# A change to a kernel

A Trainium2 kernel in Tile. Each change is traced through the code before it is run; then its result is given, and at the end why.

## The inputs

From the reference program:

~~~python
D_MODEL = 1024
BATCH = 1
SEQ = 2048
DEPTH = 1
G_GROUPS = 8
G_WIDTH = 512
G_HEAD = G_WIDTH // G_GROUPS
CHUNK = 128
R_WIDTH = 512
R_HEAD = 64
R_HEADS = R_WIDTH // R_HEAD
DECAY_LORA = 32
AAA_LORA = 32
GATE_LORA = 96
D_FF = 4 * D_MODEL
ALPHA = (2.0 * DEPTH) ** 0.25
BETA = (8.0 * DEPTH) ** -0.25
LN_EPS = 1e-5
GN_EPS = 64e-5
R_SHIFT_COLS = 3 * R_WIDTH + DECAY_LORA + AAA_LORA + GATE_LORA
IN_COLS = 2 * G_WIDTH + R_SHIFT_COLS + 2 * D_MODEL
kernel_name = 'hybrid_gmlp_rwkv7_deepnorm_adaln'
_first_inputs = setup_inputs
~~~

The reference program's inputs, by name, type and shape:

~~~text
x: float32 [1, 2048, 1024]
c: float32 [1, 1024]
w_ada: float32 [1, 1024, 6144]
b_ada: float32 [1, 6144]
w_in: float32 [1, 1024, 4768]
b_in: float32 [1, 4768]
g_ln_v: float32 [1, 512]
b_ln_v: float32 [1, 512]
w_spatial: float32 [1, 8, 128, 128]
b_spatial: float32 [1, 8, 128]
mu_shift: float32 [1, 1696]
w0: float32 [1, 512]
w_decay_up: float32 [1, 32, 512]
a0: float32 [1, 512]
w_aaa_up: float32 [1, 32, 512]
w_gate_up: float32 [1, 96, 512]
k_k: float32 [1, 512]
k_a: float32 [1, 512]
r_k: float32 [1, 8, 64]
gn_gain: float32 [1, 512]
gn_bias: float32 [1, 512]
w_branch_a: float32 [1, 512, 1024]
w_branch_b: float32 [1, 512, 1024]
w_out: float32 [1, 1024, 1024]
b_out: float32 [1, 1024]
ln1_g: float32 [1, 1024]
ln1_b: float32 [1, 1024]
w_ff1: float32 [1, 1024, 4096]
b_ff1: float32 [1, 4096]
w_ff2: float32 [1, 4096, 1024]
b_ff2: float32 [1, 1024]
ln2_g: float32 [1, 1024]
ln2_b: float32 [1, 1024]
~~~

## The kernel

This version passes the check below. Parts that the changes do not touch are left out, as marked.

~~~python
from contextlib import ExitStack
from itertools import chain
import concourse.bass as bass
import concourse.tile as tile
from concourse import mybir
from concourse.masks import make_identity
F32 = mybir.dt.float32
F32R = mybir.dt.float32r
AF = mybir.ActivationFunctionType
ALU = mybir.AluOpType
AX = mybir.AxisListType
PSUM = bass.MemoryType.PSUM
DRAM = bass.MemoryType.DRAM
P = 128
D = 1024
S = 2048
KT = D // P
TB = 512
NB = S // TB
HB = 128
C = 64
NC = HB // C
GW = 512
RW = 512
NP = 4
DFF = 4096
LN_EPS = 1e-5
GN_EPS = 64e-5
ALPHA = 2.0 ** 0.25
WB = 3
HC = 4
ORDERED = {mybir.EngineType.PE}
# ... lines 33 to 37 left out
Y_L = 6
Y_INV = 2.5
Y_T = 12
Y_C = 2
Y_G = 8
Y_A1 = 2
Y_A2 = 3
# ... lines 45 to 48 left out
Y_O = 1
Y_M = 8
# ... lines 51 to 53 left out
Y_ML = 1
Y_LN = 7
Y_H = 6
Y_Z2 = 7
Y_Z = 4
Y_T1 = 2
Y_L2 = 3
LA = 1
NF = 2
NL = 4
S_H = 'a'
S_H2 = 'v'
S_F = 'a'
KAPPA = 0.6065306597126334
FW = C + 96 + 6 * P
VCOLS = {}
# ... lines 70 to 79 left out
NV = _n
class Body:
    def __init__(self, tc, A, out, dbg=None, nblocks=NB):
        self.tc, self.nc, self.A, self.out = tc, tc.nc, A, out
        self.dbg = dbg or {}
        self.nblocks = nblocks
        with ExitStack() as ctx:
            self.ctx = ctx
            self.main()
    def pool(self, ctx, name, bufs=1, **kw):
        return ctx.enter_context(self.tc.tile_pool(name=name, bufs=bufs, **kw))
    def dump(self, key, ap):
        if key in self.dbg:
            self.nc.sync.dma_start(out=self.dbg[key], in_=ap)
    def main(self):
        nc, ctx = self.nc, self.ctx
        self.const = self.pool(ctx, "const")
        self.wp = self.pool(ctx, "wp")
        self.work = self.pool(ctx, "work")
        self.zp = self.pool(ctx, "zp")
        self.xp = self.pool(ctx, "xp")
        self.spill = {}
        self.ps = self.pool(ctx, "ps", space=PSUM)
        self.dr = self.pool(ctx, "dr", bufs=2, space=DRAM)
        with self.tc.manual_schedule(engines=ORDERED):
            self.run()
    def run(self):
# ... lines 107 to 112 left out
        right.close()
        self.rp = self.pool(self.right, "r0", side="right", reuse_waits="tile")
        def fill():
            yield from self.proj_rwkv(0)
            yield from self.uv(0)
            if nb > 1:
                yield from self.gates(0, then=lambda j: self.load_h_part(1, j))
                yield from self.proj_rwkv(1)
                yield from self.uv(1)
                yield from self.gates(1)
            else:
                yield from self.gates(0)
# ... lines 125 to 127 left out
        for b in range(nb):
# ... lines 129 to 143 left out
            if not last:
                self.rp = self.pool(self.right, f"r{b + 1}", side="right", reuse_waits="tile")
                bg = chain(self.rwkv(b + 1), self.merge_load(b + 1))
            if more:
# ... lines 148 to 170 left out
    def go(self, gen):
        for _ in gen:
            pass
    lat = 1.0
    def weave(self, gen, bg, drain=True):
        due = 0.0
        for _ in gen:
            due -= 1.0
            while due <= 0.0:
                w = next(bg, None)
                if w is None:
                    due = 1e9
                else:
                    due += w * self.lat
        if drain:
            self.go(bg)
    def vec(self, name, i=0, w=1):
        o, _ = VCOLS[name]
        return self.vecs[:, o + i:o + i + w]
    def setup(self):
        nc, A, const = self.nc, self.A, self.const
        self.vecs = const.tile([P, NV], F32, name="vecs")
        nc.sync.dma_start(out=self.vecs, in_=A["vecs"])
        self.ident = const.tile([P, P], F32, name="ident")
        make_identity(nc, self.ident)
        strict_incl = const.tile([P, 2, C], F32, name="mask_e")
        incl_strict = const.tile([P, 2, C], F32, name="mask_o")
# ... lines 198 to 206 left out
        self.scanmask = const.tile([P, HB], F32, name="scanmask")
        nc.vector.memset(self.scanmask, 1.0)
        nc.vector.memset(self.scanmask.rearrange("p (c t) -> p c t", t=C)[:, :, 0:1], 0.0)
        self.neghalf = const.tile([P, 32], F32, name="neghalf")
        nc.gpsimd.memset(self.neghalf, -0.5)
        self.unit0 = const.tile([P, 8, 32], F32, name="unit0")
# ... lines 213 to 218 left out
        self.ind = const.tile([P, 2], F32, name="ind")
# ... lines 220 to 222 left out
        self.hones = const.tile([P, P], F32, name="hones")
        nc.gpsimd.memset(self.hones, 0.0)
        for half in (0, 1):
            r = slice(half * C, half * C + C)
            nc.gpsimd.memset(self.hones[r, r], 1.0)
        self.hv = const.tile([P, 16 + 4 * 6], F32, name="hv")
# ... lines 229 to 232 left out
        nc.vector.tensor_scalar(hb[:, 24:28], self.vec("k_k", 0, 4), -1.0, None, op0=ALU.mult)
        nc.vector.tensor_scalar(hb[:, 28:32], self.vec("k_k", 0, 4), 0.5, None, op0=ALU.mult)
        nc.vector.tensor_scalar(hb[:, 32:36], self.vec("k_a", 0, 4), 0.5, None, op0=ALU.mult)
        nc.vector.tensor_scalar(hb[:, 36:40], self.vec("k_a", 0, 4), -0.5, 1.0, op0=ALU.mult, op1=ALU.add)
        self.b_gate_h, self.w0_h, self.a0_h = hb[:, 0:16], hb[:, 16:20], hb[:, 20:24]
        self.kk_n, self.kk_h, self.ka_h, self.ka_c = hb[:, 24:28], hb[:, 28:32], hb[:, 32:36], hb[:, 36:40]
        self.mix = const.tile([P, 2, 14], F32, name="mix")
# ... lines 240 to 243 left out
        self.carry = const.tile([P, 14], F32, name="carry")
        nc.vector.memset(self.carry, 0.0)
        self.Sc = [const.tile([P, NP, C], F32, name=f"Sc{i}") for i in range(2)]
# ... lines 247 to 249 left out
        self.mod = const.tile([P, 48], F32, name="mod")
        self.sc1p = const.tile([P, 8], F32, name="sc1p")
        self.first_tiles()
        self.lora = const.tile([P, 2, RW], F32R, name="lora")
        lr = self.sp.tile([P, 2, RW], F32, name="lraw", tag="lraw")
        for i in range(4):
            nc.sync.dma_start(out=lr[i * 32:i * 32 + 32], in_=A["lora"])
        nc.scalar.copy(out=self.lora, in_=lr)
        nc.vector.tensor_sub(lr[C:], lr[C:], self.lora[C:].bitcast(F32))
        nc.scalar.copy(out=self.lora[C:], in_=lr[C:])
        self.gup = const.tile([96, RW], F32, name="gup")
        nc.sync.dma_start(out=self.gup, in_=A["w_gate_up"])
    def spatial_bias(self, wsT, spB, ones):
        nc, A = self.nc, self.A
        rs = self.ps.tile([P, 4, P], F32, name="rs", tag="mm", bufs=4)
        for g in range(8):
            r = slice((g % 2) * C, (g % 2) * C + C)
            nc.tensor.matmul(rs[r, g // 2], lhsT=ones, rhs=wsT[:, g], start=True, stop=True)
        for dt in range(4):
            nc.vector.scalar_tensor_tensor(spB[:, dt], rs[:, dt], self.vec("b_ln_v", dt), spB[:, dt],
                                           op0=ALU.mult, op1=ALU.add)
        self.spBd = self.dr.tile([P, 4, P], F32, name="spBd", tag="spBd", bufs=1)
        nc.gpsimd.dma_start(out=self.spBd, in_=spB)
    def first_tiles(self):
# ... lines 274 to 278 left out
        pss = [self.ps.tile([P, TB], F32, name=f"first{o}", tag="mm" if o % 2 else "rw", bufs=4) for o in range(8)]
        for k in range(KT):
            self.mods([k, 8 + k], sp, 8)
            nc.vector.tensor_scalar(self.sc1p[:, k:k + 1], self.mod[:, 8 + k:9 + k], 1.0, None, op0=ALU.add)
            if k % 2 == 0:
                xr = self.wp.tile([P, 2, TB], F32, name="xraw", tag="raw", bufs=3)
                nc.sync.dma_start(out=xr, in_=A["xT"][0, k // 2])
            raw = sp.tile([P, FW], F32, name="fraw", tag="fraw", bufs=3)
            nc.sync.dma_start(out=raw, in_=A["w_first"][k])
            wh, wl = (sp.tile([P, FW], F32R, name=f"first{x}", tag=f"first{x}", bufs=3) for x in "hl")
# ... lines 289 to 293 left out
    def setup2(self):
        nc, const = self.nc, self.const
        yield Y_M0
        for n in range(16, 16 + M1):
            self.mods([n])
            yield Y_M
        g = const.tile([P, 2, 8], F32, name="gvec")
        nc.vector.tensor_scalar(g[:, 0], self.mod[:, 16:24], 0.5, None, op0=ALU.mult)
        nc.vector.tensor_mul(g[:, 1], self.mod[:, 16:24], self.vec("b_out", 0, 8))
        self.gdram = self.dr.tile([2, KT, P], F32, name="gdram", tag="gdram", bufs=1)
        nc.sync.dma_start(out=self.gdram.rearrange("a k p -> p a k"), in_=g, allow_slow_non_contiguous=True)
    def setup3(self):
        nc, const = self.nc, self.const
# ... lines 307 to 309 left out
        sc2p = const.tile([P, 8], F32, name="sc2p")
        nc.vector.tensor_scalar(sc2p, self.mod[:, 32:40], 1.0, None, op0=ALU.add)
        f = const.tile([P, 4, 8], F32, name="lnf")
        nc.vector.tensor_mul(f[:, 0], sc2p, self.vec("ln1_g", 0, 8))
        nc.vector.tensor_mul(f[:, 1], sc2p, self.vec("ln1_b", 0, 8))
        nc.vector.tensor_add(f[:, 1], f[:, 1], self.mod[:, 24:32])
        nc.vector.tensor_scalar(f[:, 2], self.vec("ln1_g", 0, 8), ALPHA, None, op0=ALU.mult)
        nc.vector.tensor_mul(f[:, 3], self.mod[:, 40:48], self.vec("b_ff2", 0, 8))
        nc.vector.scalar_tensor_tensor(f[:, 3], self.vec("ln1_b", 0, 8), ALPHA, f[:, 3], op0=ALU.mult, op1=ALU.add)
        self.lnf = f
    def load_silu(self, pool):
        nc = self.nc
        self.siluB = pool.tile([P, D], F32, name="siluB")
        nc.sync.dma_start(out=self.siluB, in_=self.A["c"].partition_broadcast(P))
        t = self.wp.tile([P, D], F32, name="sig", tag="raw", bufs=3)
        nc.scalar.activation(t, self.siluB, AF.Tanh, scale=0.5)
        nc.vector.scalar_tensor_tensor(self.siluB, t, 1.0, self.siluB, op0=ALU.add, op1=ALU.mult)
    def load_ws(self, wsT):
        nc = self.nc
        nc.sync.dma_start(out=wsT, in_=self.A["wsT"])
        nc.gpsimd.affine_select(out=wsT, in_=wsT, pattern=[[0, 8], [1, P]], base=0,
                                channel_multiplier=-1, compare_op=ALU.is_ge, fill=0.0)
    def mods(self, tiles, pool=None, bufs=3):
        nc = self.nc
        for n in tiles:
            w = (pool or self.wp).tile([P, D], F32, name="wada", tag="raw", bufs=bufs)
            nc.sync.dma_start(out=w, in_=self.A["w_ada"][n])
            nc.vector.scalar_tensor_tensor(w, w, 0.5, self.siluB, op0=ALU.mult, op1=ALU.mult,
                                           accum_out=self.mod[:, n:n + 1])
            nc.vector.tensor_add(self.mod[:, n:n + 1], self.mod[:, n:n + 1], self.vec("b_ada", n))
    def split(self, src, hi, lo, eng=None):
        nc = self.nc
        if eng == "v":
            nc.vector.tensor_copy(out=hi, in_=src)
        else:
            nc.scalar.copy(out=hi, in_=src)
        nc.vector.tensor_sub(lo, src, hi.bitcast(F32))
    def order(self):
        A, nb = self.A, self.nblocks
        def proj(b):
            if b:
                yield A["w_xwa"], KT * C
                yield A["w_xg"], KT * 96
            for p in range(0 if b else 2, NP):
                for j in range(3):
                    yield A["w_rkv"][4 * j + p], D
        def uv():
            for name in ("w_v", "w_u"):
                for n in range(4):
                    yield A[name][n], D
        def gates():
            for n in range(16):
                yield A["w_gate"][n], D
# ... lines 363 to 365 left out
        for b in range(nb):
# ... lines 367 to 377 left out
            for q in range(nq):
                for n in range(max(NF, q * HC + (q > 0)), min((q + 1) * HC + 1, nq * HC)):
                    yield A["w_ff1"][n], D
                for _ in range(2 if b == nb - 1 and q == nq - 1 else 1):
                    for n in range(HC):
                        yield A["w_ff2"][q, n], D
    def weights(self, n=D):
        while len(self.ahead) <= LA:
            w = next(self.todo, None)
            if w is None:
                break
            self.ahead.append((w[1], self.fetch(*w)))
        m, w = self.ahead.pop(0)
        assert m == n
        return w
    def fetch(self, src, n=D, pool=None):
        raw = self.wp.tile([P, D], F32, name="wraw", tag="raw", bufs=3)
        self.nc.sync.dma_start(out=raw[:, :n], in_=src)
        hi, lo = [(pool or self.wp).tile([P, D], F32R, name=t, tag=t, bufs=2 if pool else WB) for t in ("whi", "wlo")]
        self.split(raw[:, :n], hi[:, :n], lo[:, :n])
        return hi, lo
    def mm3(self, ps, wh, wl, xh, xl, start, stop):
        nc = self.nc
        nc.tensor.matmul(ps, lhsT=wh, rhs=xh, start=start, stop=False)
        nc.tensor.matmul(ps, lhsT=wh, rhs=xl, start=False, stop=False)
        nc.tensor.matmul(ps, lhsT=wl, rhs=xh, start=False, stop=stop)
    def fm(self, xs, m=P, kt=KT, koff=0, each=None):
        hi, lo = self.weights(kt * m)
        ps = self.ps.tile([P, TB], F32, name="fm_ps", tag="mm", bufs=4)
        for k in range(kt):
            self.mm3(ps[:m], hi[:, k * m:(k + 1) * m], lo[:, k * m:(k + 1) * m],
                     xs[0][koff + k], xs[1][koff + k], k == 0, k == kt - 1)
            if k % 2:
                if each:
                    each(k // 2)
                yield
        return ps[:m]
    def rsqrt(self, out, var, eps, scale=1.0):
        nc = self.nc
        nc.vector.tensor_scalar(out, var, scale, eps, op0=ALU.mult, op1=ALU.add)
        nc.gpsimd.tensor_tensor(out=out, in0=out, in1=self.neghalf[:out.shape[0], :out.shape[1]], op=ALU.pow)
    def xtiles(self):
        return tuple([self.xp.tile([P, TB], F32R, name=f"x{n}{k}", tag=f"x{n}{k}") for k in range(KT)] for n in "hl")
    def load_h(self, b):
        for j in range(4):
            self.load_h_part(b, j)
            yield Y_H
    def load_h_part(self, b, j):
        nc = self.nc
        if j == 0:
            self.h_of, self.hT = b, ([], [])
        raw = self.wp.tile([P, 2, TB], F32, name="xraw", tag="raw", bufs=3)
        nc.sync.dma_start(out=raw, in_=self.A["xT"][b, j])
        for kk in range(2):
            k = 2 * j + kk
            for n, ts in zip("hl", self.hT):
                ts.append(self.xp.tile([P, TB], F32R, name=f"x{n}{k}", tag=f"x{n}{k}"))
            self.load_h_tile(raw[:, kk], k, self.hT[0][k], self.hT[1][k])
    def load_h_tile(self, x, k, hi, lo):
        t = self.work.tile([P, TB], F32, name="ht", tag="t2", bufs=3)
        self.nc.scalar.activation(t, x, AF.Identity, scale=self.sc1p[:, k:k + 1], bias=self.mod[:, k:k + 1])
        self.split(t, hi, lo, S_H)
    def shift_mix(self, ps, m, name, i, c, out):
        nc = self.nc
        mu, nm, nb = self.vec("mu_" + name, i)[:m], self.mix[:m, 0, c:c + 1], self.mix[:m, 1, c:c + 1]
        zr = self.work.tile([P, TB + 1], F32, name="zraw", tag="zraw", bufs=2)[:m]
        nc.gpsimd.tensor_copy(out=zr[:, 0:1], in_=self.carry[:m, c:c + 1])
        nc.scalar.activation(zr[:, 1:], ps, AF.Identity, bias=self.vec("b_" + name, i)[:m])
        nc.gpsimd.tensor_copy(out=self.carry[:m, c:c + 1], in_=zr[:, TB:TB + 1])
        nc.scalar.activation(out, ps, AF.Identity, scale=nm, bias=nb)
        nc.vector.scalar_tensor_tensor(out, zr[:, 0:TB], mu, out, op0=ALU.mult, op1=ALU.add)
    def proj_rwkv(self, b):
        nc, A = self.nc, self.A
        if self.h_of != b:
            self.go(self.load_h(b))
        xwa = self.work.tile([C, TB], F32, name="xwa", tag="t2", bufs=3)
        pp = self.pre[0] if b == 0 else (yield from self.fm(self.hT, m=C))
        self.shift_mix(pp, C, "xwa", 0, 12, xwa)
        nc.scalar.activation(xwa[0:32], xwa[0:32], AF.Tanh)
        xg = self.work.tile([96, TB], F32, name="xg", tag="t2", bufs=3)
        pp = self.pre[1] if b == 0 else (yield from self.fm(self.hT, m=96))
        self.shift_mix(pp, 96, "xg", 0, 13, xg)
        nc.scalar.activation(xg, xg, AF.Tanh, scale=0.5)
        nc.vector.tensor_scalar(xg, xg, 0.5, 0.5, op0=ALU.mult, op1=ALU.add)
        xd = self.dr.tile([TB // HB, 96, HB], F32, name="xd", tag="xd", bufs=2)
        xs = self.dr.tile([TB // HB, 2, C, HB], F32, name="xs", tag="xs", bufs=2)
        parts = [self.work.tile([C, TB], F32R, name=f"xwa{n}", tag="t2", bufs=3) for n in range(2)]
        self.split(xwa, *parts)
        for n in range(2):
            nc.sync.dma_start(out=xs[:, n].rearrange("h p t -> p h t"), in_=parts[n].bitcast(F32).rearrange("p (h t) -> p h t", t=HB))
        nc.sync.dma_start(out=xd.rearrange("h p t -> p h t"), in_=xg.rearrange("p (h t) -> p h t", t=HB))
        zd = [self.dr.tile([TB // HB, P, 3, HB], F32, name=f"zd{p}", tag=f"zd{p}", bufs=2) for p in range(NP)]
        self.spill["z", b] = (xd, xs, zd)
        for p in range(NP):
            for j in range(3):
                i = 4 * j + p
                t = self.work.tile([P, TB], F32, name="zmix", tag="t2", bufs=3)
                pp = self.pre[2 + 3 * p + j] if b == 0 and p < 2 else (yield from self.fm(self.hT))
                self.shift_mix(pp, P, "rkv", i, i, t)
                nc.sync.dma_start(out=zd[p][:, :, j].rearrange("h p t -> p h t"),
                                    in_=t.rearrange("p (h t) -> p h t", t=HB))
    def rwkv(self, b):
        self.spill["yb", b] = self.dr.tile([P, NP, TB], F32, name="ybd", tag="ybd", bufs=2)
        nh = TB // HB
        q = [{} for _ in range(nh)]
        self.lat = (LAT0, LAT1, LAT2, LAT3)[b]
# ... lines 484 to 492 left out
    def rwkv_a(self, b, h, q):
        nc, rp, ps = self.nc, self.rp, self.ps
        work = rp
        ts = slice(h * HB, h * HB + HB)
        E, O = slice(0, C), slice(C, P)
        half = (E, O)
        ch = lambda ap: ap.rearrange("p (c t) -> p c t", t=C)
        G = [rp.tile([P, NP, NC, P], F32, name=f"G{i}", tag=f"G{i}", bufs=2) for i in range(2)]
        AB = rp.tile([P, NP, NC, P], F32, name="AB", tag="AB", bufs=2)
        BK = rp.tile([P, NP, NC, P], F32, name="BK", tag="BK", bufs=2)
        PC = rp.tile([P, NC, NP], F32, name="PC", tag="PC", bufs=2)
        ksq = rp.tile([P, NP, HB], F32, name="ksq", tag="ksq", bufs=1)
        if b == h == 0:
            yield Y_Z
        xd, xs, zd = self.spill["z", b]
        xwa = rp.tile([P, 2, HB], F32R, name="xwa", tag="xwa", bufs=1)
        for i in range(4):
            nc.sync.dma_start(out=xwa[i * 32:i * 32 + 32].bitcast(F32),
                              in_=xs[h, i % 2].rearrange("(a p) t -> p a t", a=2))
        xg = rp.tile([96, HB], F32, name="xg", tag="xg", bufs=2)
        nc.sync.dma_start(out=xg, in_=xd[h])
        zq = rp.tile([P, NP, 3, HB], F32, name="zq", tag="zq", bufs=2)
        if b or h:
            for p in range(NP):
                nc.sync.dma_start(out=zq[:, p], in_=zd[p][h])
        pst = lambda shape, name: ps.tile(shape, F32, name=name, tag="rw", bufs=4)
        ca, cr = (0, C), (C, 0)
        w1 = lambda name, bufs=1: rp.tile([P, HB], F32, name=name, tag=name, bufs=bufs)
        def first(p):
            fs = slice(p * P, p * P + P)
            if b == h == 0:
                nc.sync.dma_start(out=zq[:, p], in_=zd[p][h])
            zr, zk, zv = (zq[:, p, j] for j in range(3))
            ua = pst([P, 2, HB], "ua")
            for i in range(2):
                nc.tensor.matmul(ua[:, i], lhsT=self.lora[:, i, fs], rhs=xwa[:, i], start=True, stop=True)
            sg = w1("sg")
            nc.scalar.activation(sg, ua[:, 0], AF.Tanh, scale=0.5, bias=self.w0_h[:, p:p + 1])
            at = w1("at")
            nc.scalar.activation(at, ua[:, 1], AF.Tanh, scale=0.5, bias=self.a0_h[:, p:p + 1])
            nc.vector.tensor_scalar(sg, sg, 1.0, None, op0=ALU.add)
            cum = w1("cum")
            nc.vector.tensor_tensor_scan(cum, self.scanmask, sg, 0.0, op0=ALU.mult, op1=ALU.add)
            pt = rp.tile([P, NC, C + 1], F32, name="pt", tag="pt", bufs=2)
            nc.gpsimd.memset(pt[:, :, 0:1], 1.0)
            nc.scalar.activation(pt[:, :, 1:], ch(cum), AF.Exp, scale=-0.5 * KAPPA)
            pinv = w1("pinv")
            nc.scalar.activation(pinv, cum, AF.Exp, scale=0.5 * KAPPA)
            nc.gpsimd.tensor_copy(out=PC[:, :, p], in_=pt[:, :, C])
            kp = w1("kp", 2)
            nc.vector.tensor_scalar(kp, at, self.ka_h[:, p:p + 1], self.ka_c[:, p:p + 1], op0=ALU.mult, op1=ALU.add)
            nc.vector.tensor_mul(kp, kp, zk)
            t1 = w1("t1")
            nc.vector.scalar_tensor_tensor(t1, at, 1.0, pinv, op0=ALU.add, op1=ALU.mult)
            bk = rp.tile([P, NC, P], F32, name="bk", tag="bk", bufs=2)
            for i, r in enumerate(half):
                nc.vector.scalar_tensor_tensor(G[i][r, p, :, ca[i]:ca[i] + C], ch(zk)[r], self.kk_n[r, p:p + 1],
                                               pt[r, :, 0:C], op0=ALU.mult, op1=ALU.mult)
                nc.vector.tensor_mul(G[i][r, p, :, cr[i]:cr[i] + C], ch(zr)[r], pt[r, :, 1:])
                nc.vector.scalar_tensor_tensor(bk[r, :, ca[i]:ca[i] + C], ch(zk)[r], self.kk_h[r, p:p + 1],
                                               ch(t1)[r], op0=ALU.mult, op1=ALU.mult)
                nc.vector.tensor_mul(bk[r, :, cr[i]:cr[i] + C], ch(kp)[r], ch(pinv)[r])
            nc.scalar.activation(ksq[:, p], zk, AF.Square, scale=self.vec("k_k", p))
            nc.vector.scalar_tensor_tensor(kp, kp, self.vec("r_k", p), zr, op0=ALU.mult, op1=ALU.mult)
            return bk, kp
        def second(p, bk, kp):
            zr, zk, zv = (zq[:, p, j] for j in range(3))
            s0, s1 = pst([P, 3, P], "s0"), pst([P, 4, P], "s1")
            for c in range(NC):
                for i, sc in enumerate((s0, s1)):
                    nc.tensor.matmul(sc[:, c], lhsT=bk[half[i], c], rhs=G[i][half[i], p, c], start=True, stop=True)
            nc.tensor.matmul(s0[:, NC], lhsT=self.hones, rhs=kp, start=True, stop=True)
            for c in range(NC):
                nc.tensor.transpose(s1[:, NC + c], bk[:, c], self.ident)
            for i, sc in enumerate((s0, s1)):
                m = self.mask[i].rearrange("p a t -> p (a t)")[:, None, :].to_broadcast([P, NC, P])
                o = half[1 - i]
                nc.vector.tensor_mul(AB[half[i], p], sc[half[i], 0:NC], m[half[i]])
                nc.vector.tensor_mul(G[i][o, p], sc[o, 0:NC], m[o])
            nc.vector.tensor_mul(zk, s0[:, NC], zv)
            nc.scalar.copy(out=BK[:, p], in_=s1[:, NC:])
        pend = None
        for p in range(NP + 1):
            nxt = first(p) if p < NP else None
            yield Y_A1
            if pend:
                second(p - 1, *pend)
            pend = nxt
            yield Y_Z2 if b == h == 0 and 0 < p < NP - 1 else Y_A2
        ssp = pst([2, NP, HB], "ssp")
        nc.tensor.matmul(ssp, lhsT=self.ind, rhs=ksq, start=True, stop=True)
        ssq = work.tile([2, NP, HB], F32, name="ssq", tag="ssq", bufs=1)
        nc.scalar.copy(out=ssq, in_=ssp)
        U = NP * NC
        ld = self.dr.tile([4, U, 33, 32], F32, name="ld", tag="ld")
        for i in range(2):
            for f in range(2):
                fr = slice(f * 32, f * 32 + 32)
                nc.sync.dma_start(out=ld[2 * i + f, :, 32].rearrange("u t -> () u t"),
                                  in_=ssq[i:i + 1].rearrange("i p (c t) -> i (p c) t", t=C)[:, :, fr])
                nc.sync.dma_start(out=ld[2 * i + f, :, 0:32].rearrange("u s t -> s u t"),
                                  in_=AB[half[i]].rearrange("s p c t -> s (p c) t")[fr, :, ca[i] + f * 32:ca[i] + f * 32 + 32])
        q.update(ld=ld, G=G, AB=AB, BK=BK, PC=PC, zq=zq, xg=xg)
        yield Y_A3
    def rwkv_b(self, q):
        nc, rp, ps = self.nc, self.rp, self.ps
        work = rp
        pst = lambda shape, name: ps.tile(shape, F32, name=name, tag="rw", bufs=4)
        ca = (0, C)
        ld, AB = q["ld"], q["AB"]
        U = NP * NC
        L = work.tile([P, 33, 32], F32, name="L", tag="L", bufs=1)
# ... lines 605 to 607 left out
        L = L[:, 0:32]
# ... lines 609 to 613 left out
        T = work.tile([P, 8, 32], F32, name="T", tag="T", bufs=1)
        nc.vector.tensor_mul(T, self.unit0, rn[:, None, :].to_broadcast([P, 8, 32]))
        for t in range(1, 32):
            n, w = (t - 1) // 4 + 1, (t + 1 if t % 4 else t)
            tmp = work.tile([P, 8, 32], F32, name="tmp", tag="tmp", bufs=1)
            nc.vector.tensor_mul(tmp[:, :n, :w], T[:, :n, :w], L[:, :w, t][:, None, :].to_broadcast([P, n, w]))
            nc.vector.tensor_reduce(T[:, :n, t:t + 1], tmp[:, :n, :w], axis=AX.X, op=ALU.add)
            if t % 4 == 3:
                yield Y_INV
        td = self.dr.tile([4 * U, 32, 32], F32, name="td", tag="td")
        nc.sync.dma_start(out=td.rearrange("n (i q) t -> q n i t", q=4), in_=T)
        U16 = U
        TT = rp.tile([P, U16, C], F32, name="TT", tag="TT", bufs=2)
        for i in range(2):
            for f in range(2):
                r = slice(i * C + f * 32, i * C + f * 32 + 32)
                n = (2 * i + f) * U
                nc.sync.dma_start(out=TT[r, :, f * 32:f * 32 + 32], in_=td[n:n + U].rearrange("u j t -> j u t"))
            nc.gpsimd.memset(TT[i * C + 32:i * C + C, :, 0:32], 0.0)
        yield Y_T
        T11 = rp.tile([P, U16, 32], F32, name="T11", tag="tmp", bufs=1)
        zps = pst([P, U16, 32], "zps")
        Zs = rp.tile([P, U16, 32], F32, name="Zs", tag="T", bufs=1)
        tps = pst([P, U16, 32], "tps")
        qd = [(slice(i * C, i * C + 32), slice(i * C + 32, i * C + C)) for i in range(2)]
        for i, (lo, hi) in enumerate(qd):
            nc.vector.transpose(out=T11[lo].rearrange("p u t -> p (u t)"), in_=TT[lo, :, 0:32])
        yield Y_V1
        for u in range(U16):
            for i, (lo, hi) in enumerate(qd):
                nc.tensor.matmul(zps[hi, u], lhsT=AB[lo, u // NC, u % NC, ca[i] + 32:ca[i] + 64], rhs=T11[lo, u],
                                 start=True, stop=True)
        for i, (lo, hi) in enumerate(qd):
            (nc.scalar.copy if i else nc.vector.tensor_copy)(out=Zs[hi], in_=zps[hi])
        yield Y_V2
        for u in range(U16):
            for i, (lo, hi) in enumerate(qd):
                nc.tensor.matmul(tps[lo, u], lhsT=Zs[hi, u], rhs=TT[hi, u, 32:64], start=True, stop=True)
        for i, (lo, hi) in enumerate(qd):
            (nc.scalar.copy if i else nc.vector.tensor_copy)(out=TT[lo, :, 32:64], in_=tps[lo])
        q["TT"] = TT
        yield Y_V3
    def rwkv_c(self, b, h, q):
        nc, rp, ps = self.nc, self.rp, self.ps
        work = rp
        pst = lambda shape, name: ps.tile(shape, F32, name=name, tag="rw", bufs=4)
        ts = slice(h * HB, h * HB + HB)
        E, O = slice(0, C), slice(C, P)
        half = (E, O)
        cr = (C, 0)
        ybd = self.spill["yb", b]
        G, AB, BK, PC, zq, xg, TT = (q[k] for k in ("G", "AB", "BK", "PC", "zq", "xg", "TT"))
        vt = pst([P, NP, 2, C], "vt")
        for p in range(NP):
            nc.tensor.transpose(vt[:, p], zq[:, p, 2], self.ident)
        Qs = [rp.tile([P, 2, NP, C], F32, name="Q", tag="Q", bufs=2) for c in range(NC)]
        for c in range(NC):
            nc.scalar.copy(out=Qs[c][O, 0], in_=vt[half[c], :, 0])
            nc.vector.tensor_copy(out=Qs[c][E, 1], in_=vt[half[c], :, 1])
        Yt = rp.tile([P, NP, 2, C], F32, name="Yt", tag="Yt")
        for c in range(NC):
            Q, Sc = Qs[c], self.Sc[self.scur]
            for i in range(2):
                if c == 0:
                    nc.vector.tensor_copy(out=Q[half[i], i], in_=Sc[half[i]])
                else:
                    nc.vector.tensor_mul(Q[half[i], i], St[half[i]],
                                         PC[half[i], c - 1][:, :, None].to_broadcast([C, NP, C]))
            yield Y_C
            xy = pst([P, NP, C], "xy")
            us = pst([P, 2, NP, C], "us")
            for p in range(NP):
                for i in range(2):
                    nc.tensor.matmul(us[half[i], 1, p], lhsT=G[i][:, p, c, half[i]], rhs=Q[:, i, p], start=True, stop=True)
            Xs = rp.tile([P, NP, C], F32, name="Xs", tag="Xs", bufs=1)
            nc.vector.tensor_copy(out=Xs, in_=us[:, 1])
            for p in range(NP):
                for i in range(2):
                    nc.tensor.matmul(xy[half[1 - i], p], lhsT=G[i][:, p, c, half[1 - i]], rhs=Q[:, i, p], start=p == 0,
                                     stop=False, skip_group_check=True)
            yield Y_C
            for p in range(NP):
                for i in range(2):
                    r = half[i]
                    nc.tensor.matmul(us[r, 0, p], lhsT=TT[r, p * NC + c], rhs=Xs[r, p], start=True, stop=True)
            nc.vector.tensor_copy(out=Q[E, 0], in_=us[E, 0])
            nc.scalar.copy(out=Q[O, 1], in_=us[O, 0])
            yield Y_C
            for p in range(NP):
                for i in range(2):
                    nc.tensor.matmul(us[half[i], 1, p], lhsT=BK[:, p, c, half[i]], rhs=Q[:, i, p], start=True, stop=True)
            St = rp.tile([P, NP, C], F32, name="St", tag="St", bufs=2)
            nc.vector.tensor_add(St, us[:, 1], Sc)
            self.scur ^= 1
            for p in range(NP):
                for i in range(2):
                    nc.tensor.matmul(xy[half[1 - i], p], lhsT=AB[half[i], p, c, cr[i]:cr[i] + C], rhs=Q[half[i], i, p],
                                     start=False, stop=True, skip_group_check=True)
            nc.vector.tensor_mul(self.Sc[self.scur], St, PC[:, c][:, :, None].to_broadcast([P, NP, C]))
            nc.scalar.copy(out=Yt[half[c], :, 0], in_=xy[O])
            nc.vector.tensor_copy(out=Yt[half[c], :, 1], in_=xy[E])
        yv = Yt.rearrange("p k h i -> p (k h) i")
        st = work.tile([P, 2, NC * NP], F32, name="gnst", tag="gnst", bufs=1)
        sq = rp.tile([P, NC * NP, C], F32, name="gsq", tag="gsq", bufs=1)
        nc.vector.tensor_reduce(st[:, 0], yv, axis=AX.X, op=ALU.add)
        nc.vector.tensor_scalar(st[:, 0], st[:, 0], 1.0 / C, None, op0=ALU.mult)
        nc.vector.tensor_sub(yv, yv, st[:, 0][:, :, None].to_broadcast([P, NC * NP, C]))
        nc.scalar.activation(sq, yv, AF.Square)
        nc.vector.tensor_reduce(st[:, 1], sq, axis=AX.X, op=ALU.add)
        self.rsqrt(st[:, 1], st[:, 1], GN_EPS, 1.0 / C)
        nc.vector.tensor_mul(yv, yv, st[:, 1][:, :, None].to_broadcast([P, NC * NP, C]))
        yield Y_G
        yb = rp.tile([P, NP, HB], F32, name="yb", tag="yb")
        for p in range(NP):
            yp = pst([P, 2, HB], "yp")
            nc.tensor.transpose(yp[:, 0], Yt[:, p], self.ident)
            nc.tensor.matmul(yp[:, 1], lhsT=self.gup[:, p * P:p * P + P], rhs=xg, start=True, stop=True)
            y1 = rp.tile([P, HB], F32, name="y1", tag="t1", bufs=1)
            nc.scalar.activation(y1, yp[:, 0], AF.Identity, scale=self.vec("gn_gain", p), bias=self.vec("gn_bias", p))
            nc.vector.tensor_add(y1, y1, zq[:, p, 1])
            nc.vector.tensor_mul(yb[:, p], yp[:, 1], y1)
            yield Y_O
        nc.sync.dma_start(out=ybd[:, :, ts], in_=yb)
    def uv(self, b):
        nc, A, work, ps = self.nc, self.A, self.work, self.ps
        hi, lo = self.hT
        sd = self.dr.tile([P, 4, TB], F32, name="sd", tag="sd", bufs=2)
        ud = self.dr.tile([P, 4, TB], F32, name="ud", tag="ud", bufs=2)
        self.spill["ya", b] = (sd, ud)
        with ExitStack() as c:
            vp = self.pool(c, f"v{b}", reuse_waits="tile")
            wsT = vp.tile([P, 8, P], F32, name="wsT")
            self.load_ws(wsT)
            spB = vp.tile([P, 4, P], F32, name="spB")
            if b:
                nc.sync.dma_start(out=spB, in_=self.spBd)
            else:
                ones = vp.tile([P, C], F32, name="ones")
# ... lines 752 to 755 left out
            bvB = vp.tile([P, GW], F32, name="bvB")
            nc.sync.dma_start(out=bvB, in_=A["b_v"].partition_broadcast(P))
            vps = [ps.tile([P, TB], F32, name=f"vps{t}", tag="mm", bufs=4) for t in range(4)]
            for j in range(4):
                wh, wl = self.weights()
                for t in range(4):
                    tk = slice(t * P, t * P + P)
                    for kk in range(2):
                        k, w = 2 * j + kk, slice(kk * TB, kk * TB + TB)
                        self.mm3(vps[t], hi[k][:, tk], lo[k][:, tk], wh[:, w], wl[:, w], k == 0, k == KT - 1)
                    yield
            vs = []
            for t in range(4):
                v = vp.tile([P, GW], F32, name=f"v{t}")
                nc.vector.tensor_add(v, vps[t], bvB)
                vs.append(v)
            for v in vs:
                nc.scalar.activation(v, v, AF.Gelu_apprx_tanh)
                st = work.tile([P, 6], F32, name="vst", tag="vst", bufs=2)
                mv = work.tile([P, 2], F32, name="vmv", tag="vmv", bufs=2)
# ... lines 776 to 781 left out
            for n in range(4):
                pu = yield from self.fm(self.hT)
                u = work.tile([P, TB], F32, name="u", tag="t2", bufs=3)
                nc.scalar.activation(u, pu, AF.Gelu_apprx_tanh, bias=self.vec("b_u", n))
                nc.sync.dma_start(out=ud[:, n], in_=u)
            for t, v in enumerate(vs):
                sp = ps.tile([P, 4, P], F32, name="sp", tag="mm", bufs=4)
                for g in range(8):
                    r = slice((g % 2) * C, (g % 2) * C + C)
                    nc.tensor.matmul(sp[r, g // 2], lhsT=v[:, g * C:g * C + C], rhs=wsT[:, g], start=True, stop=True)
                sv = work.tile([P, 4, P], F32, name="sv", tag="t2", bufs=3)
                for dt in range(4):
                    nc.vector.scalar_tensor_tensor(sv[:, dt], sp[:, dt], self.vec("g_ln_v", dt),
                                                   spB[:, dt], op0=ALU.mult, op1=ALU.add)
                nc.sync.dma_start(out=sd[:, :, t * P:t * P + P], in_=sv)
                yield
    def gates(self, b, then=None):
        nc, A, work = self.nc, self.A, self.work
        gd = self.spill["g", b] = self.dr.tile([16, P, TB], F32, name="gd", tag="gd", bufs=2)
        hT = self.hT
        for n in range(16):
            pg = yield from self.fm(hT, each=then if n == 15 else None)
            g = work.tile([P, TB], F32, name="g", tag="t2", bufs=3)
            nc.scalar.activation(g, pg, AF.Tanh, scale=0.5, bias=self.b_gate_h[:, n:n + 1])
            nc.sync.dma_start(out=gd[n], in_=g)
    def merge_load(self, b):
        nc, work = self.nc, self.work
# ... lines 809 to 811 left out
        two = lambda name: tuple([bp.tile([P, TB], F32R, name=f"{name}{n}{k}", tag=f"{name}{n}{k}") for k in range(KT)] for n in "hl")
        self.y, self.merged = two("y"), two("m")
        for k in range(8):
            y = work.tile([P, TB], F32, name="yld", tag="t2", bufs=3)
            if k < 4:
                sd, ud = self.spill["ya", b]
                u = work.tile([P, TB], F32, name="uld", tag="t2", bufs=3)
# ... lines 819 to 825 left out
    def merge(self, b):
# ... lines 827 to 829 left out
        for n in range(8):
            pa = yield from self.fm(self.y, kt=4)
            pb = yield from self.fm(self.y, kt=4, koff=4)
            ga = bp.tile([P, 2, TB], F32, name="ga", tag="ga", bufs=2)
            nc.sync.dma_start(out=ga[:, 0], in_=gd[n])
            nc.sync.dma_start(out=ga[:, 1], in_=gd[8 + n])
            nc.vector.scalar_tensor_tensor(ga[:, 0], ga[:, 0], 1.0, pa, op0=ALU.add, op1=ALU.mult)
            nc.vector.scalar_tensor_tensor(ga[:, 1], ga[:, 1], 1.0, pb, op0=ALU.add, op1=ALU.mult)
            nc.vector.tensor_add(ga[:, 0], ga[:, 0], ga[:, 1])
            self.split(ga[:, 0], mh[n], ml[n])
    def out_proj(self, b):
        nc, A, work, ps, bp = self.nc, self.A, self.work, self.ps, self.mp
# ... lines 842 to 844 left out
        zr = self.z1 = self.zp.tile([P, KT, TB], F32, name="zr", tag="zr")
        zt = zr.rearrange("p k (t f) -> p t k f", f=P)
        st = [work.tile([P, 2, 6], F32, name=f"lst{t}", tag="lst", bufs=4) for t in range(4)]
        for nh in range(2):
            ns = slice(nh * TB, nh * TB + TB)
            gB = [bp.tile([P, TB], F32, name=f"gB{i}", tag=f"yl{2 * nh + i}") for i in range(2)]
            for i in range(2):
                nc.sync.dma_start(out=gB[i], in_=self.gdram[i].rearrange("k p -> (k p)")[ns].partition_broadcast(P))
            ops = [ps.tile([P, TB], F32, name=f"ops{t}", tag="rw" if nh else "mm", bufs=4) for t in range(4)]
            f3 = lambda ap: ap.rearrange("p (k f) -> p k f", f=P)
            xs = []
            def skip(t):
                x = bp.tile([P, TB], F32, name="xt", tag=f"yh{4 * nh + t}")
                nc.sync.dma_start(out=x, in_=A["x"][b * TB + t * P:b * TB + t * P + P, ns])
                nc.vector.scalar_tensor_tensor(x, x, ALPHA, gB[1], op0=ALU.mult, op1=ALU.add)
                xs.append(x)
            def add(j, t, wh, wl):
                tk = slice(t * P, t * P + P)
                for kk in range(2):
                    k, w = 2 * j + kk, slice(kk * TB, kk * TB + TB)
                    self.mm3(ops[t], mh[k][:, tk], ml[k][:, tk], wh[:, w], wl[:, w], k == 0, k == KT - 1)
            def rows(t):
                z = zt[:, t, 4 * nh:4 * nh + 4]
                nc.vector.tensor_mul(z, f3(ops[t]), f3(gB[0]))
                nc.vector.tensor_add(z, z, f3(xs[t]))
                nc.vector.bn_stats(st[t][:, nh], z)
                if nh:
                    mv = work.tile([P, 2], F32, name="lmv", tag="lmv", bufs=2)
                    nc.vector.bn_aggr(mv, st[t])
                    self.rsqrt(mv[:, 1:2], mv[:, 1:2], LN_EPS)
                    nc.vector.scalar_tensor_tensor(mv[:, 0:1], mv[:, 0:1], -1.0, mv[:, 1:2], op0=ALU.mult, op1=ALU.mult)
                    nc.scalar.activation(zt[:, t], zt[:, t], AF.Identity, scale=mv[:, 1:2], bias=mv[:, 0:1])
            if nh:
                ws = [self.fetch(A["w_out"][nh, j], pool=op) for j in range(2)] + [self.weights() for j in range(2)]
                for t in range(4):
                    skip(t)
                for t in range(4):
                    for j in range(4):
                        add(j, t, *ws[j])
                        yield
                    rows(t)
            else:
                for j in range(4):
                    w = self.weights()
                    skip(j)
                    for t in range(4):
                        add(j, t, *w)
                        yield
                for t in range(4):
                    rows(t)
        close.close()
    def second_input(self, zr, parts):
        nc, work, ps = self.nc, self.work, self.ps
# ... lines 898 to 900 left out
        self.pfs = [ps.tile([P, TB], F32, name=f"pf{n}", tag="rw", bufs=4) for n in range(NF)]
        def add(k, sl):
            ks = slice(k * P, k * P + P)
            for n in range(NF):
                self.mm3(self.pfs[n][:, sl], ws[n][0][:, ks], ws[n][1][:, ks], hi[k][:, sl], lo[k][:, sl],
                         k == 0, k == KT - 1)
        for t0, t1 in parts:
            sl = slice(t0 * P, t1 * P)
            for k in range(KT):
                tp = ps.tile([P, TB], F32, name="tp", tag="mm", bufs=4)[:, sl]
                for t in range(t0, t1):
                    nc.tensor.transpose(tp[:, (t - t0) * P:(t - t0 + 1) * P], zr[:, k, t * P:t * P + P], self.ident)
                h = work.tile([P, TB], F32, name="h2t", tag="t2", bufs=3)[:, sl]
                nc.scalar.activation(h, tp, AF.Identity, scale=f[:, 0, k:k + 1], bias=f[:, 1, k:k + 1])
                self.split(h, hi[k][:, sl], lo[k][:, sl], S_H2)
                nc.scalar.activation(zr[:, k, sl], tp, AF.Identity, scale=f[:, 2, k:k + 1], bias=f[:, 3, k:k + 1])
                if k >= NL:
                    add(k - NL, sl)
            for k in range(KT - NL, KT):
                add(k, sl)
        return hi, lo
    def ff(self, h2, res, last):
        nc, A, work, ps, fp = self.nc, self.A, self.work, self.ps, self.gp
        nq = DFF // P // HC
        hid = {}
        def first(n):
            pf = self.pfs[n] if n < NF else (yield from self.fm(h2))
            hh = fp.tile([P, TB], F32R, name="hh", tag="hh", bufs=HC + 1)
            hl = fp.tile([P, TB], F32R, name="hl", tag="hl", bufs=HC + 1)
            r = work.tile([P, TB], F32, name="r", tag="t2", bufs=3)
            nc.scalar.activation(r, pf, AF.Relu, bias=self.vec("b_ff1", n))
            nc.scalar.activation(r, r, AF.Square)
            self.split(r, hh, hl, S_F)
            hid[n] = (hh, hl)
# ... lines 935 to 942 left out
    def second(self, res, q, ts):
        G2 = 8 // HC
        w = ts.stop - ts.start
        for g in range(HC):
            wh, wl = self.weights()
            pfs = [self.ps.tile([P, TB], F32, name="ff2", tag="mm", bufs=4)[:, :w] for _ in range(G2)]
            order = [(i, k) for ks in (range(HC - 1), (HC - 1,)) for i in range(G2) for k in ks]
            for j, (i, k) in enumerate(order):
                o = (i * HC + k) * P
                hh, hl = self.hid[q * HC + k]
                self.mm3(pfs[i], wh[:, o:o + P], wl[:, o:o + P], hh[:, ts], hl[:, ts], k == 0, k == HC - 1)
                if j % 2 and (w == TB or j % 4 == 3):
                    yield
            for i in range(G2):
                n = g * G2 + i
                self.nc.vector.scalar_tensor_tensor(res[:, n, ts], pfs[i], self.mod[:, 40 + n:41 + n], res[:, n, ts],
                                                    op0=ALU.mult, op1=ALU.add)
    def ff_half(self, res, i):
        yield from self.second(res, DFF // P // HC - 1, slice(i * (TB // 2), (i + 1) * (TB // 2)))
    def ln2(self, b, res):
        nc, A, ps, fp, work = self.nc, self.A, self.ps, self.gp, self.work
# ... lines 964 to 966 left out
        for name in ("ln2_g", "ln2_b"):
            for i in range(2):
                w = fp.tile([P, TB], F32, name=f"lnB{i}", **({"tag": f"{name}{i}"} if last else {"tag": "hh", "bufs": HC + 1}))
                nc.sync.dma_start(out=w, in_=A[name][i * TB:i * TB + TB].partition_broadcast(P))
                lnB.append(w)
        for t in range(4):
            tps = []
            st = work.tile([P, 2, 6], F32, name="lst", tag="lst", bufs=4)
            mv = work.tile([P, 2], F32, name="lmv", tag="lmv", bufs=2)
            for i in range(2):
                tp = ps.tile([P, TB], F32, name="tq", tag="rw", bufs=4)
# ... lines 978 to 983 left out
            for i in range(2):
                y = fp.tile([P, TB], F32, name="y", **({"tag": "y", "bufs": 4} if last else {"tag": "hl", "bufs": HC + 1}))
# ... lines 986 to 995 left out
    def cols(w, m=P):
        kt = w.shape[0] // P
        return w.reshape(kt, P, w.shape[1] // m, m).transpose(2, 1, 0, 3).reshape(w.shape[1] // m, P, kt * m)
    def rows(w):
        return w.reshape(4, 2, P, w.shape[1]).transpose(0, 2, 1, 3).reshape(4, P, 2 * w.shape[1])
# ... lines 1001 to 1006 left out
    first = [w[:, 2560:2720]] + [w[:, c:c + P] for p in range(2) for c in range(1024 + p * P, 2560, RW)]
# ... lines 1008 to 1025 left out
    def put(name, v):
        o, n = VCOLS[name]
        if n == 1:
            vecs[:v.size, o] = v
        else:
            vecs[:, o:o + n] = v.reshape(n, P).T
# ... lines 1032 to 1045 left out
def kernel(**inputs):
# ... lines 1047 to 1051 left out
    A = {k: nc.dram_tensor(f"in_{k}_dram", v.shape, mybir.dt.from_np(v.dtype), kind="ExternalInput").ap()
         for k, v in arrays.items()}
    out = nc.dram_tensor("out_0_dram", (S, D), F32, kind="ExternalOutput").ap()
# ... lines 1055 to 1059 left out
~~~

## The check

Each version is built for the chip and then run in the instruction-level simulator with its race detector on. The run must end, and the outputs must be finite and agree with the reference within bounds. A version can fail by a data race, a semaphore race, a deadlock, NaN or inf, wrong values, a read of memory that it has not written, or a refusal by the build. The simulator fills memory that was never written with NaN and refuses most reads of bytes that still belong to an earlier tile. Tile gives a tile its slot at its first write; tiles of one tag take their slots in the order in which the code first writes them, while other ready work may be reordered; a deadlock over slots is found when the kernel is built.

## Change 1, to the kernel above

~~~diff
--- before.py
+++ after.py
@@ -518,14 +518,18 @@
         pst = lambda shape, name: ps.tile(shape, F32, name=name, tag="rw", bufs=4)
         ca, cr = (0, C), (C, 0)
         w1 = lambda name, bufs=1: rp.tile([P, HB], F32, name=name, tag=name, bufs=bufs)
+        if b == h == 0:
+            for p in range(NP):
+                nc.sync.dma_start(out=zq[:, p], in_=zd[p][h])
+        uas = [pst([P, 2, 2, HB], "ua") for _ in range(NP // 2)]
+        for p in range(NP):
+            for i in range(2):
+                nc.tensor.matmul(uas[p // 2][:, p % 2, i], lhsT=self.lora[:, i, p * P:p * P + P], rhs=xwa[:, i],
+                                 start=True, stop=True)
+        yield Y_A1
         def first(p):
-            fs = slice(p * P, p * P + P)
-            if b == h == 0:
-                nc.sync.dma_start(out=zq[:, p], in_=zd[p][h])
             zr, zk, zv = (zq[:, p, j] for j in range(3))
-            ua = pst([P, 2, HB], "ua")
-            for i in range(2):
-                nc.tensor.matmul(ua[:, i], lhsT=self.lora[:, i, fs], rhs=xwa[:, i], start=True, stop=True)
+            ua = uas[p // 2][:, p % 2]
             sg = w1("sg")
             nc.scalar.activation(sg, ua[:, 0], AF.Tanh, scale=0.5, bias=self.w0_h[:, p:p + 1])
             at = w1("at")
@@ -555,15 +559,22 @@
             nc.scalar.activation(ksq[:, p], zk, AF.Square, scale=self.vec("k_k", p))
             nc.vector.scalar_tensor_tensor(kp, kp, self.vec("r_k", p), zr, op0=ALU.mult, op1=ALU.mult)
             return bk, kp
-        def second(p, bk, kp):
+        def second(ps_, made):
+            sc = {p: (pst([P, 3, P], "s0"), pst([P, 4, P], "s1")) for p in ps_}
+            for p in ps_:
+                for c in range(NC):
+                    for i in range(2):
+                        nc.tensor.matmul(sc[p][i][:, c], lhsT=made[p][0][half[i], c], rhs=G[i][half[i], p, c],
+                                         start=True, stop=True)
+            for p in ps_:
+                bk, kp = made[p]
+                s0, s1 = sc[p]
+                nc.tensor.matmul(s0[:, NC], lhsT=self.hones, rhs=kp, start=True, stop=True)
+                for c in range(NC):
+                    nc.tensor.transpose(s1[:, NC + c], bk[:, c], self.ident)
+            return sc
+        def third(p, s0, s1):
             zr, zk, zv = (zq[:, p, j] for j in range(3))
-            s0, s1 = pst([P, 3, P], "s0"), pst([P, 4, P], "s1")
-            for c in range(NC):
-                for i, sc in enumerate((s0, s1)):
-                    nc.tensor.matmul(sc[:, c], lhsT=bk[half[i], c], rhs=G[i][half[i], p, c], start=True, stop=True)
-            nc.tensor.matmul(s0[:, NC], lhsT=self.hones, rhs=kp, start=True, stop=True)
-            for c in range(NC):
-                nc.tensor.transpose(s1[:, NC + c], bk[:, c], self.ident)
             for i, sc in enumerate((s0, s1)):
                 m = self.mask[i].rearrange("p a t -> p (a t)")[:, None, :].to_broadcast([P, NC, P])
                 o = half[1 - i]
@@ -571,16 +582,18 @@
                 nc.vector.tensor_mul(G[i][o, p], sc[o, 0:NC], m[o])
             nc.vector.tensor_mul(zk, s0[:, NC], zv)
             nc.scalar.copy(out=BK[:, p], in_=s1[:, NC:])
-        pend = None
-        for p in range(NP + 1):
-            nxt = first(p) if p < NP else None
-            yield Y_A1
-            if pend:
-                second(p - 1, *pend)
-            pend = nxt
-            yield Y_Z2 if b == h == 0 and 0 < p < NP - 1 else Y_A2
-        ssp = pst([2, NP, HB], "ssp")
-        nc.tensor.matmul(ssp, lhsT=self.ind, rhs=ksq, start=True, stop=True)
+        made = {}
+        for p0 in range(0, NP, 2):
+            for p in (p0, p0 + 1):
+                made[p] = first(p)
+                yield Y_A1 + Y_A2
+            sc = second((p0, p0 + 1), made)
+            if p0 + 2 == NP:
+                ssp = pst([2, NP, HB], "ssp")
+                nc.tensor.matmul(ssp, lhsT=self.ind, rhs=ksq, start=True, stop=True)
+            for p in (p0, p0 + 1):
+                third(p, *sc[p])
+            yield Y_A2
         ssq = work.tile([2, NP, HB], F32, name="ssq", tag="ssq", bufs=1)
         nc.scalar.copy(out=ssq, in_=ssp)
         U = NP * NC
@@ -724,10 +737,13 @@
         nc.vector.tensor_mul(yv, yv, st[:, 1][:, :, None].to_broadcast([P, NC * NP, C]))
         yield Y_G
         yb = rp.tile([P, NP, HB], F32, name="yb", tag="yb")
+        yps = [pst([P, 2, 2, HB], "yp") for _ in range(NP // 2)]
         for p in range(NP):
-            yp = pst([P, 2, HB], "yp")
-            nc.tensor.transpose(yp[:, 0], Yt[:, p], self.ident)
-            nc.tensor.matmul(yp[:, 1], lhsT=self.gup[:, p * P:p * P + P], rhs=xg, start=True, stop=True)
+            nc.tensor.transpose(yps[p // 2][:, p % 2, 0], Yt[:, p], self.ident)
+        for p in range(NP):
+            nc.tensor.matmul(yps[p // 2][:, p % 2, 1], lhsT=self.gup[:, p * P:p * P + P], rhs=xg, start=True, stop=True)
+        for p in range(NP):
+            yp = yps[p // 2][:, p % 2]
             y1 = rp.tile([P, HB], F32, name="y1", tag="t1", bufs=1)
             nc.scalar.activation(y1, yp[:, 0], AF.Identity, scale=self.vec("gn_gain", p), bias=self.vec("gn_bias", p))
             nc.vector.tensor_add(y1, y1, zq[:, p, 1])
~~~

### Trace

1. The hunks, in order.
 - Hunk 1: the `zq` loads for `b == h == 0` move ahead of `first`. Two tiles `uas` of [P, 2, 2, HB], PSUM tag "rw" (bufs=4), replace four `ua` tiles, and their eight matmuls come first.
 - Hunk 2: `second` now takes a pair of indices, makes four score tiles on tag "rw", issues all score matmuls of the pair, then the `hones` matmuls and transposes. `third` holds the evacuation.
 - Hunk 3: the driver loop goes by pairs, and `ssp` (tag "rw") is issued before the last two `third` calls.
 - Hunk 4: in `rwkv_c`, two `yps` tiles of [P, 2, 2, HB] replace four `yp` tiles, with the transposes first and the gate matmuls after.

2. Shapes. `uas` holds 2*2*128 = 512 fp32, which is 2 KiB, exactly one bank. `uas[p // 2][:, p % 2, i]` is [P, 128]: p=0 gives `uas[0][:, 0]`, p=1 gives `uas[0][:, 1]`, p=3 gives `uas[1][:, 1]`. `s1` is 4*128 fp32, one bank, and `s0` is 1.5 KiB, padded to one. `yps` fits a bank as well. No PSUM growth comes from the tag, which keeps four slots. The operands keep their engines and memories: matmul from SBUF to PSUM, and ACT and DVE reading PSUM.

3. Do several `start=True` matmuls in one bank harm each other? Each region of `uas` and `yps` is written by one matmul or one transpose with no later accumulation. The Trainium skill's PSUM page states that `first_mm` clears bits and not data, so finished columns survive. That closes for hunks 1, 2 and 4.

4. Moved reads. For `b == h == 0` the `zq` loads all come before `first(0)`, and each `first(p)` reads `zq[:, p]` after its writer. `xwa` is loaded by four DMAs before the matmuls, over rows i*32 to i*32+32 for i = 0..3, which is all 128 partitions. `self.lora` comes from setup. Whether `zd` rows 2 and 3 have been produced by that point depends on `Y_Z` and on a caller partly left out; Tile's tracking orders the read after the DRAM write in any case, if the write is issued earlier in the code. `run` is partly left out here, so nothing further is claimed.

5. Slots of tag "rw" through the first pair. First writes in code order are: `uas[0]` (p=0), `uas[1]` (p=2), then in `second((0, 1), made)` the p=0 loop writes `s0_0` and `s1_0`, and the p=1 loop writes `s0_1` and `s1_1`.
 - With all four slots at this generator's disposal: `uas[0]` in A, `uas[1]` in B, `s0_0` in C, `s1_0` in D.
 - `s0_1` needs A, whose readers are the `sg` and `at` activations of `first(0)` and `first(1)`. Both calls come before `second`, so A frees.
 - `s1_1` needs a fifth place: B, C, D, or A again.
 The question is which of these can be freed before `s1_1`'s first matmul.

6. C and D. `s0_0` is read by `third(0)`, whose `tensor_mul(zk, s0[:, NC], zv)` needs `matmul(s0[:, NC], lhsT=self.hones, rhs=kp)`. `s1_0` needs the transposes into `s1[:, NC + c]`. In the new `second` both stand in the second `for p in ps_` loop, after the p=1 score matmuls that include `s1_1`. The kernel runs under `manual_schedule(engines=ORDERED)` with `ORDERED = {mybir.EngineType.PE}`, so TensorE work keeps the code's order. C and D therefore free only after `s1_1` has been written. A, now `s0_1`, is in the same state.

7. B. `uas[1]` is read by the `sg` and `at` activations of `first(2)` and `first(3)`. Those stand later in the code, but on ACT, where ready work may be pulled forward. Could they run early and free B?
 - `first(2)`: `sg` (bufs=1) frees once the scan of p=1 has run, and `at` (bufs=1) frees after the `kp` and `t1` ops of p=1. Both activations of p=2 can run.
 - `first(3)`: its `at` needs the `at` of p=2 released. That one is read by `nc.vector.tensor_scalar(kp, at, ...)` of p=2, which is the first write of the third `kp` tile.
 - `kp` is `w1("kp", 2)`: the slots hold p=0 and p=1. The p=0 tile is last read by the `hones` matmul of p=0, which follows `s1_1` on TensorE.
 So `kp` of p=2 cannot be written, `at` of p=2 is not released, `at` of p=3 is not written, and `uas[1]` keeps B.

8. The ring in full: `s1_1`'s first matmul waits for a slot; B waits for `at` of p=3; that waits for `kp` of p=2; that waits for the `hones` matmul of p=0; that waits behind `s1_1` on TensorE. The other three slots wait on the same matmuls. `bk` with bufs=2 shuts the same door a second time, since the transposes of `bk` for p=0 also follow. In the earlier code `ua` of p was read out in `first(p)` and only one `s0`, `s1` pair was open besides, so at most three were needed there. The foreground's own "rw" tiles, such as `pfs`, can only lessen the free slots.

9. Is the second pair sound on its own? There `uas` would be finished, and the four score tiles would fill the tag. `ssp` waits for one of them, freed by `third(2)` on DVE and ACT, which needs no TensorE work after `ssp`. No ring there.

10. Hunk 4: `yps[0]` and `yps[1]` take two slots after `xy` and `us` have been read out, and the transposes read `Yt` after the last `tensor_mul(yv, ...)`. The gate matmuls use `xg` and `self.gup` as before. Reads of `yps` go to `y1` (bufs=1), released by the final `tensor_mul` on DVE, and in that `tensor_mul` to `yb`. No ring and no stale read.

11. Weighing. Banks and shapes close; the order of the `zd` rows was left open in step 4. The fault found is the demand for five live "rw" tiles in the first pair while four slots exist, with every release lying behind the blocked matmul on an ordered engine. It holds for every schedule that keeps TensorE order, and is met at the first `rwkv_a` call. The forecast is a deadlock over slots, found when the kernel is built.

Verdict before the run: it deadlocks (chance of passing: 4 in 100).

### Result

The version deadlocked.

~~~text
DeadlockException: Deadlock detected!
Tile kp_941 (needed by I-942, InstTensorScalarPtr from kernel.py::547) is waiting for a slot of tag 'kp' (without tag= or offset=, a tile's tag is its name) of pool 'r0' (bufs=2); all of that tag's slots are held by kp_730, kp_804.
Tile at_1048 (needed by I-1049, InstActivation from kernel.py::536) is waiting for a slot of tag 'at' (without tag= or offset=, a tile's tag is its name) of pool 'r0' (bufs=1); all of that tag's slots are held by at_930.
Tile bk_946 (needed by I-949, InstTensorScalarPtr from kernel.py::556) is waiting for a slot of tag 'bk' (without tag= or offset=, a tile's tag is its name) of pool 'r0' (bufs=2); all of that tag's slots are held by bk_735, bk_809.
Tile whi_1030 (needed by I-1032, InstTensorCopy from kernel.py::345) is waiting for a slot of tag 'whi' (without tag= or offset=, a tile's tag is its name) of pool 'wp' (bufs=3); all of that tag's slots are held by whi_830, whi_869, whi_967.
Tile pinv_1056 (needed by I-1057, InstActivation from kernel.py::544) is waiting for a slot of tag 'pinv' (without tag= or offset=, a tile's tag is its name) of pool 'r0' (bufs=1); all of that tag's slots are held by pinv_938.
Tile s1_883 (needed by I-889, InstMatmult from kernel.py::567) is waiting for a slot of tag 'rw' of pool 'ps' (bufs=4); all of that tag's slots are held by s0_880, s0_882, s1_881, ua_696.
Tile zraw_3006 (needed by I-3007, InstTensorCopy from kernel.py::444) is waiting for a slot of tag 'zraw' (without tag= or offset=, a tile's tag is its name) of pool 'work' (bufs=2); all of that tag's slots are held by zraw_957, zraw_996.
Tile pt_1551 (needed by I-1552, InstMemset from kernel.py::541) is waiting for a slot of tag 'pt' (without tag= or offset=, a tile's tag is its name) of pool 'r0' (bufs=2); all of that tag's slots are held by pt_1242, pt_1384.
[cut]
~~~

## Trying a fix

Steps 5 to 8 found this fault: `s1_883` waits for tag 'rw' with bufs=4, held by `s0_880`, `s1_881`, `s0_882` and `ua_696`, while `kp_941`, `at_1048` and `bk_946` wait as traced. The projection must be made per pair, and scores must be released without later TensorE work.

~~~diff
--- before.py
+++ after.py
@@ -519,16 +519,16 @@
         ca, cr = (0, C), (C, 0)
         w1 = lambda name, bufs=1: rp.tile([P, HB], F32, name=name, tag=name, bufs=bufs)
-        if b == h == 0:
-            for p in range(NP):
+        yield Y_A1
+        def lift(p0):
+            ua = pst([P, 2, 2, HB], "ua")
+            for p in (p0, p0 + 1):
+                for i in range(2):
+                    nc.tensor.matmul(ua[:, p % 2, i], lhsT=self.lora[:, i, p * P:p * P + P], rhs=xwa[:, i],
+                                     start=True, stop=True)
+            return ua
+        def first(p, ua):
+            if b == h == 0:
                 nc.sync.dma_start(out=zq[:, p], in_=zd[p][h])
-        uas = [pst([P, 2, 2, HB], "ua") for _ in range(NP // 2)]
-        for p in range(NP):
-            for i in range(2):
-                nc.tensor.matmul(uas[p // 2][:, p % 2, i], lhsT=self.lora[:, i, p * P:p * P + P], rhs=xwa[:, i],
-                                 start=True, stop=True)
-        yield Y_A1
-        def first(p):
             zr, zk, zv = (zq[:, p, j] for j in range(3))
-            ua = uas[p // 2][:, p % 2]
             sg = w1("sg")
             nc.scalar.activation(sg, ua[:, 0], AF.Tanh, scale=0.5, bias=self.w0_h[:, p:p + 1])
@@ -561,31 +561,32 @@
             return bk, kp
         def second(ps_, made):
-            sc = {p: (pst([P, 3, P], "s0"), pst([P, 4, P], "s1")) for p in ps_}
+            scs = [pst([P, 2, NC, P], f"s{i}") for i in range(2)]
             for p in ps_:
                 for c in range(NC):
                     for i in range(2):
-                        nc.tensor.matmul(sc[p][i][:, c], lhsT=made[p][0][half[i], c], rhs=G[i][half[i], p, c],
+                        nc.tensor.matmul(scs[i][:, p % 2, c], lhsT=made[p][0][half[i], c], rhs=G[i][half[i], p, c],
                                          start=True, stop=True)
+            hn, tr = pst([P, 2, P], "hn"), pst([P, 2, NC, P], "tr")
             for p in ps_:
                 bk, kp = made[p]
-                s0, s1 = sc[p]
-                nc.tensor.matmul(s0[:, NC], lhsT=self.hones, rhs=kp, start=True, stop=True)
+                nc.tensor.matmul(hn[:, p % 2], lhsT=self.hones, rhs=kp, start=True, stop=True)
                 for c in range(NC):
-                    nc.tensor.transpose(s1[:, NC + c], bk[:, c], self.ident)
-            return sc
-        def third(p, s0, s1):
+                    nc.tensor.transpose(tr[:, p % 2, c], bk[:, c], self.ident)
+            return scs, hn, tr
+        def third(p, scs, hn, tr):
             zr, zk, zv = (zq[:, p, j] for j in range(3))
-            for i, sc in enumerate((s0, s1)):
+            for i, sc in enumerate(scs):
                 m = self.mask[i].rearrange("p a t -> p (a t)")[:, None, :].to_broadcast([P, NC, P])
                 o = half[1 - i]
-                nc.vector.tensor_mul(AB[half[i], p], sc[half[i], 0:NC], m[half[i]])
-                nc.vector.tensor_mul(G[i][o, p], sc[o, 0:NC], m[o])
-            nc.vector.tensor_mul(zk, s0[:, NC], zv)
-            nc.scalar.copy(out=BK[:, p], in_=s1[:, NC:])
+                nc.vector.tensor_mul(AB[half[i], p], sc[half[i], p % 2], m[half[i]])
+                nc.vector.tensor_mul(G[i][o, p], sc[o, p % 2], m[o])
+            nc.vector.tensor_mul(zk, hn[:, p % 2], zv)
+            nc.scalar.copy(out=BK[:, p], in_=tr[:, p % 2])
         made = {}
         for p0 in range(0, NP, 2):
+            ua = lift(p0)
             for p in (p0, p0 + 1):
-                made[p] = first(p)
-                yield Y_A1 + Y_A2
+                made[p] = first(p, ua[:, p % 2])
+                yield Y_A1 + (Y_Z2 if b == h == 0 and p < NP - 1 else Y_A2)
             sc = second((p0, p0 + 1), made)
             if p0 + 2 == NP:
@@ -593,5 +594,5 @@
                 nc.tensor.matmul(ssp, lhsT=self.ind, rhs=ksq, start=True, stop=True)
             for p in (p0, p0 + 1):
-                third(p, *sc[p])
+                third(p, *sc)
             yield Y_A2
         ssq = work.tile([2, NP, HB], F32, name="ssq", tag="ssq", bufs=1)
@@ -749,5 +750,5 @@
             nc.vector.tensor_add(y1, y1, zq[:, p, 1])
             nc.vector.tensor_mul(yb[:, p], yp[:, 1], y1)
-            yield Y_O
+        yield NP * Y_O
         nc.sync.dma_start(out=ybd[:, :, ts], in_=yb)
     def uv(self, b):
~~~

Scores now fill two banks that DVE alone releases, before `hn` and `tr` need slots; each `ua` is read from earlier work only. Peak unavoidable demand falls to two, leaving room for foreground tiles such as `pfs`. Loads of `zd` rows 2 and 3 return to `first`, with at least the old delay, since the early loads likely preceded their writers. `yps` is now read before any yield. Unprinted interleaving in `rwkv` remains the main risk. Chance of passing: 80 in 100.

The patched version passed the check.

The run confirms slots and data order together; it tests no hunk alone and nothing ran on a chip. The patch cures the fault and gives up projecting all four `p` first. "The projection must be made per pair, and scores must be released without later TensorE work" is too strong: this ring opens as soon as `uas[1]` can be read out without work behind `s1_1`. By the printed code a second `at` slot would allow that, since `at` of p=3 would then not wait for `kp` of p=2; that version was not run. Restoring the `zd` loads and moving the `yield` rest on guesses at left-out lines.

## Why change 1 failed

The deciding rule comes from the code: a PSUM slot is released only after its tile's last reader, and that reader may itself wait, through the slots of its output tag, for TensorE work that `ORDERED` keeps behind the blocked matmul.

Before change 1 the same `at` and `kp` sizes were safe because each `ua` served one `p` and was written after the scores, `hones` matmul and transposes of `p - 2`, with one `s0`, `s1` pair open.

On a chip. The build stops while the instructions are being ordered, so no program exists and nothing reaches a chip.

The trace in hindsight. Step 7 decided it, with step 6 supplying the TensorE order, and the count of five tiles in step 11 holds.

One remark in step 8 is false: "`bk` with bufs=2 shuts the same door a second time". The `at` of p=2 is read only by the `kp` and `t1` lines, and neither needs the `bk` of p=2. That `bk` does wait, but it is no link in the release of `uas[1]`.

Step 4 left the `zd` producers open. The patched version moved those loads back into `first`, so its pass does not settle whether the early loads were sound. The schedule in step 9 was not run as traced either, since the patched version also changed the score tiles.

To carry over. When batching matmuls keeps more PSUM tiles of one tag open, find each allocation that has no free slot left. Some tile that holds a slot must then be releasable first. Follow that tile's readers through the slots of their output tags, and check that neither they nor the tile's remaining writes wait for a TensorE instruction that the kept order places behind the blocked one.
